# A change to a kernel

A Trainium2 kernel in Tile for eight cores. Each change is traced through the code before it is run; then its result is given, and at the end why.

## The inputs

From the reference program:

~~~python
D_MODEL = 1024
BATCH = 1
SEQ = 512
DEPTH = 1
DEC_BATCH = 1
DEC_SEQ = 2048
PAST_LEN = 128
HEAD_DIM = 64
N_Q_HEADS = 8
N_KV_HEADS = 2
GQA_GROUP = N_Q_HEADS // N_KV_HEADS
D_ATTN = N_Q_HEADS * HEAD_DIM
D_KV = N_KV_HEADS * HEAD_DIM
WINDOW = 128
BLOCK = 128
POOL_WINDOWS = (2, 4, 8, 16)
N_POOL_GROUPS = len(POOL_WINDOWS)
D_POOL = 256
POOL_GROUP_DIM = D_POOL // N_POOL_GROUPS
D_HYENA = 256
HYENA_ORDER = 2
FILTER_BANDS = 16
FILTER_EMB = 1 + 2 * FILTER_BANDS
FILTER_HIDDEN = 64
N_FILTERS = 2 * HYENA_ORDER
DECAY_FAST_PCT = 0.3
DECAY_SLOW_PCT = 1.5
DECAY_TARGET = 1e-2
SHORT_CONV = 3
D_IN_PROJ = D_ATTN + 2 * D_KV + D_POOL + (HYENA_ORDER + 1) * D_HYENA
D_CAT = D_ATTN + D_POOL + D_HYENA
D_FF = 2816
FFN_CONV = 3
EPS = 1e-6
NEG_INF = -1e30
kernel_name = "hymba_style_bidir_hybrid_encoder"
~~~

The reference program's inputs, by name, type and shape, before any split over the cores:

~~~text
x_prompt: bfloat16 [1, 512, 1024]
x_sample: bfloat16 [1, 2048, 1024]
norm1_g: bfloat16 [1, 1024]
w_in: bfloat16 [1, 1024, 1792]
q_norm_g: bfloat16 [1, 64]
k_norm_g: bfloat16 [1, 64]
attn_sink: bfloat16 [1, 8]
pool_w: bfloat16 [1, 4, 64, 64]
pool_scale: bfloat16 [1, 256]
hy_conv_w: bfloat16 [1, 3, 768]
hy_conv_b: bfloat16 [1, 768]
filt_w1: bfloat16 [1, 33, 64]
filt_b1: bfloat16 [1, 64]
filt_freq1: bfloat16 [1, 64]
filt_w2: bfloat16 [1, 64, 64]
filt_b2: bfloat16 [1, 64]
filt_freq2: bfloat16 [1, 64]
filt_w3: bfloat16 [1, 64, 1024]
hy_bias: bfloat16 [1, 2, 256]
out_norm_g: bfloat16 [1, 1024]
w_out: bfloat16 [1, 1024, 1024]
norm2_g: bfloat16 [1, 1024]
w_ffn_in: bfloat16 [1, 1024, 5632]
ffn_conv_w: bfloat16 [1, 3, 5632]
ffn_conv_b: bfloat16 [1, 5632]
w_ffn_out: bfloat16 [1, 2816, 1024]
~~~

## The kernel

This version passes the check below. Parts that the changes do not touch are left out, as marked.

~~~python
from contextlib import ExitStack
import ml_dtypes
import numpy as np
import concourse.bass as bass
import concourse.tile as tile
from concourse import mybir
BF = mybir.dt.bfloat16
F32 = mybir.dt.float32
ALU = mybir.AluOpType
ACT = mybir.ActivationFunctionType
AX = mybir.AxisListType
GROUPS = [list(range(8))]
EPS = 1e-6
NEG = -1e30
LS, LP = 2048, 512
ZN = 321
NW1 = 4
def input_shard_spec():
    return {}
def _bf(a):
    return np.ascontiguousarray(np.asarray(a, np.float32).astype(ml_dtypes.bfloat16))
def _fft_tables(L):
# ... lines 23 to 33 left out
    def blocks(m):
        out = np.zeros((32, kk, 32))
        for c in range(c4):
            out[c * nn : c * nn + nn, :, c * nn : c * nn + nn] = m
        return out
# ... lines 39 to 68 left out
def _z_table():
    cols = []
    for L in (LS, LP):
        t = np.arange(L + 1, dtype=np.float64)
        bands = np.linspace(1e-4, 15, 16)
        ang = 2 * np.pi * t[:, None] * bands[None] / L
        cols.append(np.concatenate([(t / (L - 1))[:, None], np.cos(ang), -np.sin(ang)], 1))
    z = np.zeros((33, 8 * ZN))
    z[:, :2562] = np.concatenate(cols, 0).T
    return _bf(z.reshape(33, 8, ZN).transpose(1, 0, 2))
def _chan(p):
    return np.concatenate([h * 128 + 16 * p + np.arange(16) for h in range(2)])
# ... lines 81 to 141 left out
NCORE = 1152 + 672 + 32 + 4
def kernel(tc, ins, outs):
    nc = tc.nc
    TS, TP = _fft_tables(LS), _fft_tables(LP)
    SEQS = (("s", TS), ("p", TP))
# ... lines 147 to 172 left out
    A = {k: v[0] for k, v in ins.items()}
# ... lines 174 to 176 left out
    def evac(out, in_):
        alt[0] += 1
        if alt[0] % 2:
            nc.vector.tensor_copy(out, in_)
        else:
            nc.scalar.copy(out, in_)
    with ExitStack() as st:
        cp = st.enter_context(tc.sbuf_pool(name="cp", bufs=1, side="left"))
        wk = st.enter_context(tc.sbuf_pool(name="wk", bufs=2, side="left"))
# ... lines 186 to 190 left out
        def hb(name):
            return ph.tile([128, 512], F32, name=name, tag="hb")
        def hts(name):
            return ph.tile([128, 512], F32, name=name, tag="hb")[:].bitcast(BF)
        def big(name):
            return pb.tile([128, 512], F32, name=name, tag="big")
        def tps(name):
            return pt.tile([128, 1024], BF, name=name, tag="tps")
        def acc(name):
            return pa.tile([128, 512], F32, name=name, tag="acc")
        dma = nc.sync.dma_start
        dma2 = nc.scalar.dma_start
        SYNC = mybir.DependencyInfo(mybir.DependencyClass.Sync, mybir.DependencyReason.DATA)
        def gate(inst, dep):
            tc.add_manual_dep(inst.ins, dep.ins.name, SYNC, reason="paced load")
        cst = cp.tile([128, 4, 128], BF, name="cst")
        I = cst[:, 0, :]
        ONES = cst[:, 1, :]
        BD = cst[:, 2, :]
        nhalf = cp.tile([128, 1], F32, name="nhalf")
        nc.vector.memset(nhalf[:], -0.5)
        epst = cp.tile([128, 1], F32, name="epst")
        nc.vector.memset(epst[:], EPS)
        fj, fh, ff = ExitStack(), ExitStack(), ExitStack()
# ... lines 215 to 219 left out
        xo = [cp.tile([128, 1024], BF, name=f"xo{i}", tag=f"xo{i}") for i in range(2)]
        xpo = cp.tile([64, 1024], BF, name="xpo", tag="xpo")
        x96 = jp.tile([96, 1024], BF, name="x96")
        def dyn(src, off, n):
            return src[bass.ds(off, n), :]
        dma3 = nc.gpsimd.dma_start
        zs = fp.tile([33, ZN], BF, name="zs")
        FL = cp.tile([128, 4], BF, name="FL")
        g1b = jp.tile([128, 1024], BF, name="g1b")
        W = jp.tile([128, 8, 1792], BF, name="W")
        wv = w_in.rearrange("(k p) n -> p k n", p=128)
        fw1 = cp.tile([33, 64], BF, name="fw1")
        fcr = cp.tile([64, 4], BF, name="fcr")
        fw2 = cp.tile([64, 64], BF, name="fw2")
        core = cp.tile([128, NCORE], BF, name="core")
        def own(t):
            return t[bass.ds(pid, 1)].rearrange("o p f -> (o p) f")
# ... lines 237 to 256 left out
        tab["f1"] = cp.tile([128, 2, 2 * KH], BF, name="f1")
        tab["c5"] = cp.tile([KK, 2, H1], BF, name="c5")
        for n, T in SEQS:
            tab["w2" + n] = hy.tile([128, KH, 160], BF, name="w2" + n)
            tab["dec" + n] = fp.tile([128, T["nn"], 32], BF, name="dec" + n)
            tab["w3" + n] = hy.tile([128, KK + 1, 64], BF, name="w3" + n)
        def load_tab(key, eng=None):
            return (eng or dma)(out=tab[key][:], in_=dr[key][:])
        fw3 = cp.tile([64, 2, 2, 32], BF, name="fw3")
# ... lines 266 to 270 left out
        w2c = hp.tile([128, KH * 64], BF, name="w2c", tag="Vs")[:].rearrange("p (k c) -> p k c", c=64)
        dma(out=w2c, in_=dr["w2c"][:])
        hbias = cp.tile([1, 2, 2, 16], BF, name="hbias")
        dma(out=hbias[:], in_=A["hy_bias"].rearrange("o (h c) -> o h c", h=2)[:, :, bass.ds(pid * 16, 16)].unsqueeze(0))
        wcr = cp.tile([96, 3], BF, name="wcr")
        D = cp.tile([97, 3, 96], BF, name="D")
        cwv = A["hy_conv_w"].rearrange("j (m c) -> m c j", m=6)
        cbv = A["hy_conv_b"].rearrange("(m c) -> m c", m=6)
        for m in range(6):
            dma(out=wcr[16 * m : 16 * m + 16, :], in_=cwv[m][bass.ds(pid * 16, 16)], allow_slow_non_contiguous=True)
        dma(out=D[96:97, 1, :].rearrange("o (m c) -> o m c", m=6), in_=cbv[:, bass.ds(pid * 16, 16)].unsqueeze(0))
        dma(out=core[:], in_=own(dr["core"]))
        dma(out=W[:, :, 0:512], in_=wv[:, :, 0:512])
        zero = fp.tile([128, 512], BF, name="zero")
# ... lines 285 to 288 left out
        tw = cp.tile([1, 1], F32, name="tw")
        nc.scalar.activation(tw[:], nhalf[0:1, :], ACT.Sin)
        def rstd(out, ss, D_):
            P, w = out.shape
            nc.gpsimd.tensor_scalar(out, ss, 1.0 / D_, EPS, ALU.mult, ALU.add)
            return nc.gpsimd.tensor_tensor(out, out, nhalf[0:P, :].to_broadcast([P, w]), ALU.pow)
        def rms(x, P, D_, out, after=None):
            junk = wk.tile([128, 1024], BF, name="junk", tag="junk", bufs=1)
            ss = wk.tile([128, 1], F32, name="ss", tag="ss", bufs=4)
            sq_ = nc.scalar.activation(junk[0:P, 0 : x.shape[-1]], x, ACT.Square, accum_out=ss[0:P, :])
            if after is not None:
                gate(sq_, after)
            return rstd(out, ss[0:P, :], D_)
        C_O, C_80 = 8, 272
        hT = jp.tile([128, 8, 352], BF, name="hT")
        def norm_T(x, P, c0, flag=None, dve=False):
            rs = wk.tile([128, 1], F32, name="rs", tag="rs", bufs=4)
            if dve:
                jd = wk.tile([128, 1024], BF, name="jd", tag="h2")
                nc.vector.tensor_tensor_reduce(jd[0:P, :], x, x, 1.0 / 1024, EPS, ALU.mult, ALU.add, rs[0:P, :])
                pw = nc.gpsimd.tensor_tensor(rs[0:P, :], rs[0:P, :], nhalf[0:P, :], ALU.pow)
            else:
                pw = rms(x, P, 1024, rs[0:P, :])
            if flag is not None:
                nc.vector.tensor_tensor(rs[0:P, :], rs[0:P, :], flag, ALU.mult)
            h2 = wk.tile([128, 1024], BF, name="h2", tag="h2")
            nc.vector.tensor_scalar(h2[0:P, :], x, rs[0:P, :], None, ALU.mult)
            hm = nc.vector.tensor_tensor(h2[0:P, :], h2[0:P, :], g1b[0:P, :], ALU.mult)
            ps = tps("hps")
            v = ps[:].rearrange("p (k t) -> p k t", k=8)
            for kb in range(8):
                nc.tensor.transpose(v[:, kb, 0:P], h2[0:P, kb * 128 : kb * 128 + 128], cst[0:P, 0, 0:P])
            P_ = min(P, 80) if flag is not None else P
            evac(hT[:, :, c0 : c0 + P_], v[:, :, 0:P_])
            if flag is not None:
                nc.scalar.copy(hT[:, :, 0:8], v[:, :, 80:88])
                nc.scalar.copy(hT[:, :, 264:272], v[:, :, 88:96])
            return pw, hm
        norm_T(xo[0][:], 128, C_O)
        h_1 = norm_T(xo[1][:], 128, C_O + 128)[1]
        last_pow, last_h = norm_T(x96[:], 96, C_80, FL[0:96, 2:3])
        fcf = cp.tile([64, 4], F32, name="fcf")
# ... lines 331 to 333 left out
        MAG = 12582912.0
        hsh = zs
        hmine = fp.tile([64, ZN], BF, name="hmine")
        for li, (wt, src) in enumerate(((fw1, zs), (fw2, hmine))):
            ps = hb("fl")
            nc.tensor.matmul(ps[0:64, 0:ZN], wt[:], src[:], start=True, stop=True)
            a = fp.tile([64, ZN], F32, name="fa", tag="fa")
            fa = nc.vector.tensor_scalar(a[:], ps[0:64, 0:ZN], fcf[:, 2 * li : 2 * li + 1], fcf[:, 2 * li + 1 : 2 * li + 2], ALU.add, ALU.mult)
            gate(fa, (h_1, last_h)[li])
            r = fp.tile([64, ZN], F32, name="fr", tag="fr")
            nc.vector.tensor_scalar(r[:], a[:], MAG, -MAG, ALU.add, ALU.add)
            nc.vector.tensor_tensor(a[:], a[:], r[:], ALU.subtract)
            sn = nc.scalar.activation(hmine[:], a[:], ACT.Sin, scale=float(2 * np.pi * 0.999999))
        gate(sn, last_pow)
        zh = fp.tile([64, 8 * ZN], BF, name="zh")
# ... lines 349 to 352 left out
        hs_s = jp.tile([128, 6, 256], BF, name="hs_s")
        hs_p = jp.tile([128, 6, 64], BF, name="hs_p")
        for m in range(6):
            ps = big("hy")
            cols = slice(1024 + 128 * m, 1152 + 128 * m)
            for kb in range(8):
                nc.tensor.matmul(ps[:, 0:256], W[:, kb, cols], hT[:, kb, C_O : C_O + 256], start=kb == 0, stop=kb == 7)
            for kb in range(8):
                nc.tensor.matmul(ps[:, 272:336], W[:, kb, cols], hT[:, kb, C_80 + 8 : C_80 + 72], start=kb == 0, stop=kb == 7)
            nc.vector.tensor_copy(hs_s[:, m, :], ps[:, 0:256])
            nc.scalar.copy(hs_p[:, m, :], ps[:, 272:336])
        UTs = {n: hy.tile([H1, 96 * T["nn"]], BF, name="UT" + n) for n, T in SEQS}
        U = {"s": hy.tile([97, 64 + LS], BF, name="Us"), "p": hy.tile([97, 64 + LP], BF, name="Up")}
        for n, T in SEQS:
            u, L = U[n], T["L"]
            nc.gpsimd.memset(u[0:96, 0:32], 0.0)
            nc.gpsimd.memset(u[0:96, 32 + L : 64 + L], 0.0)
            nc.gpsimd.memset(u[96:97, :], 1.0)
        uv = {n: U[n][0:96, 32 : 32 + T["L"]].rearrange("p (r t) -> p r t", r=8) for n, T in SEQS}
        with tc.collective(replica_groups=GROUPS, shared_outs=[uv["p"], uv["s"]], sems=2) as cc:
# ... lines 373 to 377 left out
        for c0, blk_, rep_ in ((0, 0, 2), (64, 1, 2), (128, 0, 1)):
            nc.gpsimd.tensor_copy(
                tab["w2s"][:, :, c0 : c0 + 32 * rep_].rearrange("p k (t c) -> p k t c", t=rep_),
                w2c[:, :, 32 * blk_ : 32 * blk_ + 32].unsqueeze(2).to_broadcast([128, KH, rep_, 32]))
        wcf = cp.tile([96, 3], F32, name="wcf")
        nc.gpsimd.tensor_copy(wcf[:], wcr[:])
        for j in range(3):
            nc.gpsimd.tensor_scalar(D[0:96, j, :], cst[0:96, 0, 0:96], wcf[:, j : j + 1], None, ALU.mult)
        vr = cp.tile([128, 64], BF, name="vr")
        vf = cp.tile([128, 64], F32, name="vf")
        kg, qg, psc, gO, nsk = vf[:, 0:1], vf[:, 1:2], vf[:, 2:4], vf[:, 4:12], vf[:, 12:24]
        nsl, isl = vf[:, 24:36], vr[:, 36:44]
        PW = cp.tile([128, 2, 128], BF, name="PW")
        nc.gpsimd.memset(PW[:], 0.0)
        nc.gpsimd.memset(vr[:], 0.0)
        goA = cp.tile([128, 512], BF, name="goA")
        cvr = at.tile([44, 4, 128], BF, name="cvr")
        def small_loads():
            for v in range(2):
                dma(out=vr[64 * v : 64 * v + 64, 0:1], in_=A["k_norm_g"].unsqueeze(1))
                dma(out=vr[64 * v : 64 * v + 64, 1:2], in_=A["q_norm_g"].unsqueeze(1))
                dma(out=vr[64 * v : 64 * v + 64, 20:24], in_=A["attn_sink"][4 * v : 4 * v + 4].unsqueeze(0).to_broadcast([64, 4]))
            dma(out=vr[:, 2:4], in_=A["pool_scale"].rearrange("(k p) -> p k", p=128), allow_slow_non_contiguous=True)
            dma(out=vr[:, 4:12], in_=A["out_norm_g"].rearrange("(k p) -> p k", p=128), allow_slow_non_contiguous=True)
            dma(out=vr[:, 12:20], in_=A["attn_sink"].unsqueeze(0).to_broadcast([128, 8]))
            dma(out=vr[:, 24:56], in_=dr["nsl"][:])
            dma(out=vr[:, 56:64], in_=A["norm2_g"].rearrange("(k p) -> p k", p=128), allow_slow_non_contiguous=True)
            nc.gpsimd.tensor_copy(vf[:], vr[:])
            nc.gpsimd.tensor_scalar(nsk, nsk, -1.0, None, ALU.mult)
            for g in range(4):
                s = (g % 2) * 64
                dma(out=PW[s : s + 64, g // 2, s : s + 64], in_=A["pool_w"][g])
            dma(out=goA[:], in_=A["out_norm_g"][0:512].unsqueeze(0).to_broadcast([128, 512]))
            dma(out=xpo[:], in_=dyn(xp, pid * 64, 64))
            dma(out=cvr[:, 0:3, :], in_=A["ffn_conv_w"].rearrange("j (m p) -> m j p", p=128))
            dma(out=cvr[:, 3, :], in_=A["ffn_conv_b"].rearrange("(m p) -> m p", p=128))
        def merge(*gens):
            live = [list(g) if isinstance(g, tuple) else [g, 1] for g in gens]
            while live:
                for g in list(live):
                    for _ in range(g[1]):
                        try:
                            next(g[0])
                        except StopIteration:
                            live.remove(g)
                            break
        Kf = {}
        hid2 = zh
        def filt_kt(n, T):
            nn = T["nn"]
            base = 0 if n == "s" else LS + 1
            kt = fp.tile([128, 64, nn], BF, name="kt" + n)
            for g in range(nn // 8):
# ... lines 431 to 436 left out
                nc.vector.tensor_tensor(
                    kt[:].rearrange("p (o c) n -> p n o c", o=2)[:, g * 8 : g * 8 + 8],
                    pv.rearrange("p a (o c) -> p a o c", o=2),
                    tab["dec" + n][:, g * 8 : g * 8 + 8, :].unsqueeze(2).to_broadcast([128, 8, 2, 32]),
                    ALU.mult,
                )
                yield
            nc.vector.tensor_tensor(kt[0:1, :, 0:1], kt[0:1, :, 0:1], hbias[:].rearrange("p o h c -> p (o h c)").unsqueeze(2), ALU.add)
            Kf[n] = hy.tile([128, KK, 2 * T["ng"]], BF, name="K" + n)
            Kf["t" + n] = kt[:].rearrange("p c n -> p (c n)")
        def step1(n, T, y1, src, rows, name):
            for c0, m_ in T["cc"]:
                ps = hb(name)
                pv = ps[:, 0 : m_ * KH].rearrange("p (c k) -> p c k", c=m_)
                for i in range(m_):
                    for q in range(4):
                        nc.tensor.matmul(pv[32 * q : 32 * q + 32, i, :], src[:, 32 * (c0 + i) : 32 * (c0 + i) + 32], tab["f1"][0:rows, q % 2, KH * (q // 2) : KH * (q // 2) + KH], start=True, stop=True)
                evac(y1[:, c0 : c0 + m_, :], pv)
                yield
        def step2(n, T, y1, pair, col, name):
            ng = T["ng"]
            pvs = [hb(name)[:, 0 : m_ * ng].rearrange("p (k c) -> p k c", k=m_) for _, m_ in pair]
            for i in range(pair[0][1]):
                for hf, (k0, m_) in enumerate(pair):
                    if i < m_:
                        kl = k0 + i - KH * hf
                        nc.tensor.matmul(pvs[hf][:, i, :], tab["w2" + n][64 * hf : 64 * hf + 64, kl, 32 * col : 32 * col + 128], y1[64 * hf : 64 * hf + 64, :, kl], start=True, stop=True)
            return pvs
        def filt_K(n, T, o):
            nn, ng = T["nn"], T["ng"]
            y1 = fp.tile([128, ng, KH], BF, name="ky" + n)
            yield from step1(n, T, y1, Kf["t" + n][:, 32 * nn * o : 32 * nn * (o + 1)], 128, "ks1")
            for pair in T["kc"]:
                for (k0, m_), pv in zip(pair, step2(n, T, y1, pair, 0, "ks2")):
                    evac(Kf[n][:, k0 : k0 + m_, ng * o : ng * (o + 1)], pv)
                yield
        kT = at.tile([128, 896], BF, name="kT")
        qT = at.tile([128, 4, 320], BF, name="qT")
        vt = at.tile([128, 7, 128], BF, name="vt")
        pu = at.tile([128, 2, 352], F32, name="pu")
        def proj():
            small_loads()
            OT = ((128, C_O), (128, C_O + 128), (64, C_80 + 8))
            mine = jp.tile([128, 704], BF, name="mine")
            mv = mine[:, 320:704].rearrange("p (t d) -> p t d", t=3)
            nc.gpsimd.memset(mv[64:128, 2, :], 0.0)
            pk = tps("kTp")
            for t, (P_, c0) in enumerate(OT):
                ps = big("kv")
                for kb in range(8):
                    mm = nc.tensor.matmul(ps[0:P_, 0:256], hT[:, kb, c0 : c0 + P_], W[:, kb, 512:768], start=kb == 0, stop=kb == 7)
                if t == 1:
                    for key in ("w2p", "c5", "w3s"):
                        gate(load_tab(key), mm)
                kvs = jp.tile([128, 256], F32, name="kvs", tag="kvs", bufs=3)
                nc.scalar.copy(kvs[0:P_, 0:128], ps[0:P_, 0:128])
                nc.scalar.copy(mv[0:P_, t, :], ps[0:P_, 128:256])
                ss = wk.tile([128, 2], F32, name="kss", tag="kss", bufs=3)
                jk = jp.tile([128, 64], F32, name="jk", tag="jk", bufs=1)
                for v in range(2):
                    kv_ = kvs[0:P_, 64 * v : 64 * v + 64]
                    nc.vector.tensor_tensor_reduce(jk[0:P_, :], kv_, kv_, 1.0 / 64, EPS, ALU.mult, ALU.add, ss[0:P_, v : v + 1])
                rk = wk.tile([128, 2], F32, name="rk", tag="rk", bufs=3)
                nc.scalar.activation(ss[0:P_, :], ss[0:P_, :], ACT.Sqrt)
                nc.vector.reciprocal(rk[0:P_, :], ss[0:P_, :])
                kn = jp.tile([128, 128], BF, name="kn", tag="kn", bufs=2)
                nc.vector.tensor_tensor(
                    kn[0:P_, :].rearrange("p (v d) -> p v d", v=2),
                    kvs[0:P_, 0:128].rearrange("p (v d) -> p v d", v=2),
                    rk[0:P_, :].unsqueeze(2).to_broadcast([P_, 2, 64]),
                    ALU.mult,
                )
# ... lines 509 to 511 left out
            KV = jp.tile([128, 8, 704], BF, name="KV")
# ... lines 513 to 529 left out
            for i, (P_, c0) in enumerate(((128, C_O), (128, C_O + 128), (64, C_80 + 8))):
                ps = big("q")
                for kb in range(8):
                    nc.tensor.matmul(ps[0:P_, :], hT[:, kb, c0 : c0 + P_], W[:, kb, 0:512], start=kb == 0, stop=kb == 7)
                qs = jp.tile([128, 512], F32, name="qs", tag="qs", bufs=2)
                nc.scalar.copy(qs[0:P_, :], ps[0:P_, :])
                sq = jp.tile([128, 512], F32, name="sq", tag="sq", bufs=1)
                nc.vector.tensor_tensor(sq[0:P_, :], qs[0:P_, :], qs[0:P_, :], ALU.mult)
                ss = wk.tile([128, 8], F32, name="qss", tag="qss")
                nc.vector.tensor_reduce(ss[0:P_, :], sq[0:P_, :].rearrange("p (h d) -> p h d", h=8), axis=AX.X, op=ALU.add)
                rq = wk.tile([128, 8], F32, name="rq", tag="rq")
                nc.scalar.activation(ss[0:P_, :], ss[0:P_, :], ACT.Sqrt, scale=1.0 / 64, bias=epst[0:P_, :])
                nc.vector.reciprocal(rq[0:P_, :], ss[0:P_, :])
                nc.vector.tensor_tensor(rq[0:P_, :], rq[0:P_, :], isl[0:P_, :], ALU.mult)
                qn = jp.tile([128, 512], BF, name="qn", tag="qn", bufs=2)
                nc.vector.tensor_tensor(
                    qn[0:P_, :].rearrange("p (g v d) -> p v g d", g=4, v=2),
                    qs[0:P_, :].rearrange("p (v g d) -> p v g d", v=2, g=4),
                    rq[0:P_, :].rearrange("p (v g) -> p v g", v=2).unsqueeze(3).to_broadcast([P_, 2, 4, 64]),
                    ALU.mult,
                )
                pq = tps("qTp")
                pv = pq[:, 0 : 4 * P_].rearrange("p (g t) -> p g t", g=4)
                for g in range(4):
# ... lines 554 to 556 left out
            for b in range(2):
                ps = big("pps")
                cols = slice(768 + 128 * b, 896 + 128 * b)
                for kb in range(8):
                    nc.tensor.matmul(ps[:, 0:352], W[:, kb, cols], hT[:, kb, :], start=kb == 0, stop=kb == 7)
                evac(pu[:, b, :], ps[:, 0:352])
                yield
        def load_w1(q):
            t = pools["f1"].tile([128, 8, 256], BF, name="W1", tag="W1")
            dma(out=t[:], in_=W1v[:, :, q % 2, q // 2, :])
            return t
        W1v = w1f.rearrange("(k p) (u m c) -> p k u m c", p=128, u=2, c=256)
        W2v = w2f.rearrange("(m k p) n -> m p k n", k=2, p=128)
        catT = cp.tile([128, 2816], BF, name="catT", tag="catT")[:, 0:2560].rearrange("p (k c) -> p k c", k=8)
        rpool = cp.tile([128, 3], F32, name="rpool")
        rhy = cp.tile([128, 3], F32, name="rhy")
        cs = {}
        def dwconv(n, T):
# ... lines 575 to 577 left out
            for g in range(nn // 8):
                ps = hb("dw")
                pv = ps[:, 0:384].rearrange("p (a c) -> p a c", a=4)
                for i in range(4):
                    for j in range(3):
                        for h in range(2):
                            s0 = 32 + g * 8 + 2 * i + h + j - 1
                            K_ = 97 if j == 1 else 96
# ... lines 586 to 589 left out
        def order(n, T, o):
            nn, ng = T["nn"], T["ng"]
            UT = UTs[n]
            Z = UT if o == 0 else cs["z" + n]
            y1 = hp.tile([128, ng, KH], BF, name=f"y1{n}")
            yield from step1(n, T, y1, Z, H1, "s1")
            V = hp.tile([128, 66 * ng], BF, name=f"V{n}", tag=f"V{n}")[:, 0 : KK * ng].rearrange("p (k c) -> p k c", c=ng)
            G = hp.tile([64, KK, ng], BF, name=f"G{n}")
# ... lines 598 to 608 left out
            G2 = hp.tile([KK, ng, 64], BF, name=f"G2{n}")
            Zn = hp.tile([H1, 32 * nn], BF, name=f"Z{n}")
# ... lines 611 to 623 left out
        def back(n, T):
            nn, L = T["nn"], T["L"]
            Z = cs["z" + n]
            cz = hp.tile([128, 66 * T["ng"]], BF, name="cz" + n, tag="V" + n)[0:32, 0:L]
# ... lines 628 to 638 left out
        TT = ((128, 0), (128, 128), (64, 256))
        def nonlocal_pools():
            fj.close()
            l0 = st.enter_context(tc.sbuf_pool(name="l0", bufs=1, side="left"))
            pools["l0"] = l0
            pools["WO"] = l0.tile([128, 8, 1024], BF, name="WO", tag="WO")
            pools["x2"] = [l0.tile([P_, 1024], F32, name=f"x2{i}") for i, (P_, _) in enumerate(TT)]
            pools["f1"] = st.enter_context(tc.sbuf_pool(name="f1", bufs=NW1, side="left"))
            pools["l1"] = fx.enter_context(tc.sbuf_pool(name="l1", bufs=1, side="left"))
            dma(out=pools["WO"][:], in_=w_out.rearrange("(k p) n -> p k n", p=128))
            W1.extend(load_w1(m) for m in range(NW1))
        def wo_part(i, P_, after=None, after1=None):
            WO, x2 = pools["WO"], pools["x2"]
            c0 = 128 * i
            xres = xo[i] if i < 2 else xpo
            for hf in range(2):
                hs = slice(512 * hf, 512 * hf + 512)
                ps = big("wo")
                for kb in range(4):
                    mm = nc.tensor.matmul(ps[0:P_, :], catT[:, kb, c0 : c0 + P_], WO[:, kb, hs], start=kb == 0, stop=kb == 3)
                    if after is not None:
                        gate(mm, after)
                        after = None
                nc.vector.tensor_tensor(x2[i][:, hs], ps[0:P_, :], xres[:, hs], ALU.add)
                ps = big("wop")
                for kb in range(4, 6):
                    nc.tensor.matmul(ps[0:P_, :], catT[:, kb, c0 : c0 + P_], WO[:, kb, hs], start=kb == 4, stop=kb == 5)
                tt = nc.vector.scalar_tensor_tensor(x2[i][:, hs], ps[0:P_, :], rpool[0:P_, i : i + 1], x2[i][:, hs], ALU.mult, ALU.add)
                if after1 is not None:
                    gate(tt, after1)
# ... lines 669 to 671 left out
        def attention():
            while "fp" not in cs:
                yield
            nonlocal_pools()
            l1, WO, x2 = pools["l1"], pools["WO"], pools["x2"]
            s2 = l1.tile([128, 2, 352], F32, name="s2", tag="s2")
            s4 = l1.tile([128, 2, 352], F32, name="s4")
            gp = nc.gpsimd
            gp.tensor_tensor(s2[:, :, 1:352], pu[:, :, 0:351], pu[:, :, 1:352], ALU.add)
            gp.tensor_tensor(s4[:, :, 2:351], s2[:, :, 1:350], s2[:, :, 3:352], ALU.add)
            s8 = l1.tile([128, 352], F32, name="s8")
            s16 = l1.tile([128, 352], F32, name="s16")
            gp.tensor_tensor(s8[:, 4:349], s4[:, 1, 2:347], s4[:, 1, 6:351], ALU.add)
            gp.tensor_tensor(s16[:, 8:345], s8[:, 4:341], s8[:, 12:349], ALU.add)
            pd = l1.tile([128, 2, 336], F32, name="pd")
            IC = core[:, 1152:1824].rearrange("p (b t) -> p b t", b=2)
            for (b, lo, src) in ((0, 0, s2[0:64, 0, 8:344]), (0, 64, s4[64:128, 0, 8:344]), (1, 0, s8[0:64, 8:344]), (1, 64, s16[64:128, 8:344])):
                gp.tensor_tensor(pd[lo : lo + 64, b, :], src, IC[lo : lo + 64, b, :], ALU.mult)
            pdb = l1.tile([128, 2, 336], BF, name="pdb")
            gp.tensor_tensor(pdb[:], pd[:], pu[:, :, 8:344], ALU.subtract)
            ysq = l1.tile([128, 2, 336], BF, name="ysq")
            def pool_mm():
                for b in range(2):
                    yield
                    ps = big("pw")
                    nc.tensor.matmul(ps[:, 0:336], PW[:, b, :], pdb[:, b, :], start=True, stop=True)
                    nc.scalar.activation(ysq[:, b, :], ps[:, 0:336], ACT.Square, scale=psc[:, b : b + 1])
                    for c0, n_, d0 in ((0, 256, 0), (272, 64, 256)):
                        nc.vector.tensor_scalar(catT[:, 4 + b, d0 : d0 + n_], ps[:, c0 : c0 + n_], psc[:, b : b + 1], gO[:, 4 + b : 5 + b], ALU.mult, ALU.mult)
# ... lines 701 to 707 left out
            ND = core[:, 0:1152].rearrange("p (i k) -> p i k", i=3)
            for i in range(3):
                yield
                nh = 8 if i < 2 else 4
                nq = 128
                sums = wk.tile([128, 8], F32, name="sums", tag="sums")
                nm = wk.tile([128, 8], F32, name="nm", tag="nm")
                po = acc("po")
                ov = po[:].rearrange("p (h d) -> p h d", h=8)
                k0 = 128 * i if i < 2 else 512
                for g in range(4):
                    if i < 2:
                        hs_ = (g, g + 4)
                        pss = [big("sc"), big("sc")]
                        for kv in range(2):
                            nc.tensor.matmul(pss[kv][:, 0:384], qT[64 * kv : 64 * kv + 64, g, 128 * i : 128 * i + 128], kT[64 * kv : 64 * kv + 64, k0 : k0 + 384], start=True, stop=True)
                    else:
                        hs_ = (g,)
                        pss = [big("sc")]
# ... lines 727 to 730 left out
                    for h, ps in zip(hs_, pss):
                        hc = h if i < 2 else 8 + h
                        sc = l1.tile([128, 384], F32, name="sc", tag="scs", bufs=3)
                        nc.vector.tensor_tensor_reduce(sc[:], ps[:, 0:384], ND[:, i, :], nsl[:, hc : hc + 1], nsk[:, hc : hc + 1], ALU.add, ALU.min, nm[:, h : h + 1])
                        P = l1.tile([128, 384], BF, name="P", tag="P", bufs=3)
                        nc.scalar.activation(P[:], sc[:], ACT.Exp, bias=nm[:, h : h + 1], scale=-1.0, accum_out=sums[:, h : h + 1])
                        Ps.append(P)
                    for h, P in zip(hs_, Ps):
                        kv = h // 4
                        pp = tps("PTp")
                        for j in range(3):
                            nc.tensor.transpose(pp[:, 128 * j : 128 * j + 128], P[:, 128 * j : 128 * j + 128], I)
                        PT = l1.tile([128, 384], BF, name="PT", tag="PT", bufs=3)
                        evac(PT[:], pp[:, 0:384])
                        if i < 2:
                            for j in range(3):
                                nc.tensor.matmul(ov[:, h, :], PT[:, 128 * j : 128 * j + 128], vt[:, i + j, 64 * kv : 64 * kv + 64], start=j == 0, stop=j == 2)
                        else:
                            for j in range(3):
                                for kv in range(2):
                                    nc.tensor.matmul(ov[64 * kv : 64 * kv + 64, h, :], PT[:, 128 * j + 64 * kv : 128 * j + 64 * kv + 64], vt[:, 4 + j, 64 * kv : 64 * kv + 64], start=j == 0, stop=j == 2)
                        yield
                es = wk.tile([128, 8], F32, name="es", tag="es")
                nc.vector.tensor_tensor(es[:, 0:nh], nm[:, 0:nh], nsk[:, 0:8] if i < 2 else nsk[:, 8:12], ALU.subtract)
                nc.scalar.activation(es[:, 0:nh], es[:, 0:nh], ACT.Exp)
                nc.vector.tensor_tensor(es[:, 0:nh], es[:, 0:nh], sums[:, 0:nh], ALU.add)
                nc.vector.reciprocal(es[:, 0:nh], es[:, 0:nh])
                if i < 2:
                    a = l1.tile([128, 512], F32, name="a", tag="a", bufs=2)
                    nc.vector.tensor_tensor(a[:].rearrange("p (h d) -> p h d", h=8), ov, es[:].unsqueeze(2).to_broadcast([128, 8, 64]), ALU.mult)
                    P_ = 128
                else:
                    a2 = l1.tile([128, 4, 64], BF, name="a2", tag="a2")
                    nc.vector.tensor_tensor(a2[:], ov[:, 0:4, :], es[:, 0:4].unsqueeze(2).to_broadcast([128, 4, 64]), ALU.mult)
                    a = l1.tile([128, 512], F32, name="a", tag="a", bufs=2)
                    nc.scalar.copy(a[0:64, 0:256].rearrange("p (h d) -> p h d", h=4), a2[0:64])
                    nc.scalar.copy(a[0:64, 256:512].rearrange("p (h d) -> p h d", h=4), a2[64:128])
                    P_ = 64
                rs = wk.tile([128, 1], F32, name="rs", tag="rs", bufs=4)
                rms(a[0:P_, :], P_, 512, rs[0:P_, :])
                an = l1.tile([128, 512], BF, name="an", tag="an", bufs=2)
                nc.vector.scalar_tensor_tensor(an[0:P_, :], a[0:P_, :], rs[0:P_, :], goA[0:P_, :], ALU.mult, ALU.mult)
                pp = tps("aT")
                av = pp[:, 0 : 4 * P_].rearrange("p (k t) -> p k t", k=4)
                for kb in range(4):
                    nc.tensor.transpose(av[:, kb, :], an[0:P_, 128 * kb : 128 * kb + 128], cst[0:P_, 0, 0:P_])
                evac(catT[:, 0:4, 128 * i : 128 * i + P_], av)
                yield
# ... lines 779 to 782 left out
        def chain(*gens):
            for g in gens:
                yield from g
        def close_fp():
            ff.close()
            cs["fp"] = 1
            yield
        def both(*gens):
            live = list(gens)
            while live:
                for g in list(live):
                    try:
                        yield next(g)
                    except StopIteration:
                        live.remove(g)
# ... lines 798 to 812 left out
        )
        WO, x2 = pools["WO"], pools["x2"]
        cT = {"s": cp.tile([128, 2, 256], BF, name="cTs"), "p": cp.tile([128, 2, 64], BF, name="cTp")}
        with tc.collective(replica_groups=GROUPS, shared_outs=[cT["p"][:], cT["s"][:]], sems=2) as cc:
# ... lines 817 to 823 left out
        fcv = cp.tile([128, 4, 44], F32, name="fcv")
        pp = tps("cvt")
        cv4 = pp[:, 0:176].rearrange("p (j m) -> p j m", j=4)
        for j in range(4):
# ... lines 828 to 833 left out
        W2 = [fb.tile([128, 2, 1024], BF, name=f"W2_{m}") for m in range(11)]
        actS = fb.tile([128, 22, 256], BF, name="actS")
        hS = fb.tile([128, 8, 258], BF, name="hS")
        hC = fb.tile([128, 8, 66], BF, name="hC")
        W1g = {}
        def load_group(q0, t):
            for j in range(t.shape[-1] // 256):
                W1.append(t[:, :, 256 * j : 256 * j + 256])
                W1g[q0 + j] = dma(out=W1[-1], in_=W1v[:, :, (q0 + j) % 2, (q0 + j) // 2, :])
        W1[:] = [t[:] for t in W1]
        for q0, w in ((4, 1024), (8, 1024)):
            load_group(q0, fb.tile([128, 8, w], BF, name=f"W1b{q0}", tag=f"W1b{q0}"))
        load_group(12, fb.tile([128, 8, 1024], BF, name="W1b12", tag="W1b12"))
        load_group(16, fb.tile([128, 8, 512], BF, name="W1b16", tag="W1b16"))
        for n, c0, tiles in (("s", 0, ((0, 128, 0), (1, 128, 128))), ("p", 256, ((2, 64, 0),))):
            n_ = cT[n].shape[-1]
            sq = l0x.tile([128, 2, 256], BF, name="csq", tag="csq")
            nc.vector.tensor_tensor(sq[:, :, 0:n_], cT[n][:], cT[n][:], ALU.mult)
            for b in range(2):
                nc.scalar.activation(catT[:, 6 + b, c0 : c0 + n_], cT[n][:, b, :], ACT.Copy, scale=gO[:, 6 + b : 7 + b])
            ps = big("cn")
            for i, P_, o_ in tiles:
                for b in range(2):
                    nc.tensor.matmul(ps[0:P_, i : i + 1], sq[:, b, o_ : o_ + P_], ONES[:, 0:1], start=b == 0, stop=b == 1)
            P_, ia, ib = tiles[0][1], tiles[0][0], tiles[-1][0] + 1
            nc.vector.tensor_copy(rhy[0:P_, ia:ib], ps[0:P_, ia:ib])
            rstd(rhy[0:P_, ia:ib], rhy[0:P_, ia:ib], 256)
        fps.close()
        pf = st.enter_context(tc.psum_pool(name="pf", bufs=4))
        def x2_done(i, after=None):
            P_, c0 = TT[i]
            for hf in range(2):
                ps = pf.tile([128, 512], F32, name="wo2", tag="ff")
                for kb in range(6, 8):
                    nc.tensor.matmul(ps[0:P_, :], catT[:, kb, c0 : c0 + P_], WO[:, kb, 512 * hf : 512 * hf + 512], start=kb == 6, stop=kb == 7)
                nc.vector.scalar_tensor_tensor(x2[i][:, 512 * hf : 512 * hf + 512], ps[0:P_, :], rhy[0:P_, i : i + 1], x2[i][:, 512 * hf : 512 * hf + 512], ALU.mult, ALU.add)
            rs = wk.tile([128, 1], F32, name="rs", tag="rs", bufs=4)
            if i == 1:
                jd = wk.tile([128, 1024], BF, name="jd", tag="h2")
                nc.vector.tensor_tensor_reduce(jd[:], x2[i][:], x2[i][:], 1.0 / 1024, EPS, ALU.mult, ALU.add, rs[:])
                return rs, nc.gpsimd.tensor_tensor(rs[:], rs[:], nhalf[:], ALU.pow)
            return rs, rms(x2[i][:], P_, 1024, rs[0:P_, :], after)
        def norm2(i, rs, dst, first=None):
            P_ = TT[i][0]
            h = wk.tile([128, 1024], BF, name="h", tag="h2")
            nc.scalar.activation(h[0:P_, :], x2[i][:], ACT.Copy, scale=rs[0:P_, :])
            ps = tps("h2ps")
            v = ps[:].rearrange("p (k t) -> p k t", k=8)
            for kb in range(8):
                tr = nc.tensor.transpose(v[:, kb, 0:P_], h[0:P_, kb * 128 : kb * 128 + 128], cst[0:P_, 0, 0:P_])
            if first is not None:
                nc.vector.tensor_tensor(first[0], v[:, :, first[1] : first[1] + 1], vf[:, 56:64].unsqueeze(2), ALU.mult)
            nc.vector.tensor_tensor(dst, v[:, :, 0:P_], vf[:, 56:64].unsqueeze(2).to_broadcast([128, 8, P_]), ALU.mult)
            return tr
        HM = core[:, 1824:1856].rearrange("p (r e) -> p r e", r=8)
        def edges(name, cols, sel, dst):
            ne = sel.stop - sel.start
            ed = cols
            if type(cols) is tuple:
                ed = cp.tile([128, 8, ne], BF, name="ed" + name)
                for e, c in enumerate(cols):
                    nc.vector.tensor_copy(ed[:, :, e : e + 1], c)
            E = cp.tile([128, 8, 8 * ne], BF, name="E" + name)
            with tc.collective(replica_groups=GROUPS, shared_outs=[E[:]], sems=1) as cc:
                i1 = cc.remote_dma_broadcast_einops(E[:], ed[:].rearrange("p k e -> p (k e)"), remote_sem=cc.sems[0], repeat="R p f -> S p R f")
                cc.wait_inc(cc.sems[0], i1, acquire=[E[:]])
            def finish():
                em = cp.tile([128, 8, 8, ne], F32, name="em" + name)
                nc.vector.tensor_tensor(em[:], E[:].rearrange("p r (k e) -> p r k e", e=ne), HM[:, :, sel].unsqueeze(2).to_broadcast([128, 8, 8, ne]), ALU.mult)
                hE = cp.tile([128, 8, ne], BF, name="hE" + name)
                with nc.allow_low_precision("one nonzero term per sum"):
                    r = nc.vector.tensor_reduce(hE[:].rearrange("p k e -> p (k e)"), em[:].rearrange("p r k e -> p (k e) r"), axis=AX.X, op=ALU.add)
                dst(hE)
                return r
            return finish
        rs0, _ = x2_done(0)
        rs1, pw2 = x2_done(1)
        eda = cp.tile([128, 8, 2], BF, name="eda")
        tr0 = norm2(0, rs0, hS[:, :, 1:129], (eda[:, :, 1:2], 0))
        norm2(1, rs1, hS[:, :, 129:257], (eda[:, :, 0:1], 127))
        def put_a(hE):
            nc.vector.tensor_copy(hS[:, :, 0:258:257], hE[:])
        fin_a = edges("a", eda, slice(0, 2), put_a)
        gate(nc.scalar.activation(tw[:], nhalf[0:1, :], ACT.Gelu), pw2)
        ea = fin_a()
        for _ in wo_part(2, 64, tr0, ea):
            pass
        rs2, _ = x2_done(2, ea)
        for q in range(9, 18):
            gate(W1g[q], ea)
        def ffn_in(m, h, n, act):
            outs_ = []
            for u_ in range(2):
                ps = pf.tile([128, 512], F32, name="ff", tag="ff")
                w1t = W1[2 * (m // 2) + u_][:, :, 128 * (m % 2) : 128 * (m % 2) + 128]
                for kb in range(8):
                    mk = nc.tensor.matmul(ps[:, 0 : n + 2], w1t[:, kb, :], h[:, kb, :], start=kb == 0, stop=kb == 7)
                c_ = m + 22 * u_
                t = fb.tile([128, 256], F32, name=f"t{u_}", tag=f"t{u_}", bufs=2)[:, 0:n]
                nc.scalar.activation(t, ps[:, 1 : n + 1], ACT.Identity, bias=fcv[:, 3, c_ : c_ + 1], scale=fcv[:, 1, c_ : c_ + 1])
                nc.vector.scalar_tensor_tensor(t, ps[:, 0:n], fcv[:, 0, c_ : c_ + 1], t, ALU.mult, ALU.add)
                t2 = fb.tile([128, 256], BF, name=f"tb{u_}", tag=f"tb{u_}", bufs=3)[:, 0:n]
                nc.vector.scalar_tensor_tensor(t2, ps[:, 2 : n + 2], fcv[:, 2, c_ : c_ + 1], t, ALU.mult, ALU.add)
                outs_.append(t2)
            gl = fb.tile([128, 256], BF, name="gl", tag="gl", bufs=3)[:, 0:n]
            nc.scalar.activation(gl, outs_[0], ACT.Gelu)
            nc.vector.tensor_tensor(act[:, m, :], gl, outs_[1], ALU.mult)
            return mk
        def put_b(hE):
            nc.vector.tensor_copy(hC[:, :, 0:66:65], hE[:])
        for m in range(22):
            if m == 2:
                norm2(2, rs2, hC[:, :, 1:65])
                w2l = []
                load_group(18, pools["l0"].tile([128, 8, 1024], BF, name="W1w", tag="WO"))
                for k in range(11):
                    w2l.append(dma(out=W2[k][:], in_=W2v[k]))
                fin_b = edges("b", (hC[:, :, 64:65], hC[:, :, 1:2]), slice(2, 4), put_b)
            if m == 16:
                fin_b()
            mk = ffn_in(m, hS, 256, actS)
            if 4 <= m < 15:
                gate(w2l[m - 4], mk)
            if m == 2:
                for q in range(18, 22):
                    gate(W1g[q], mk)
        osts = outs[1][0].rearrange("(r i p) n -> i p r n", r=8, i=2)
        ostp = outs[0][0].rearrange("(r p) n -> p r n", r=8)
        def fo_sample(a, i, c0, w, y, after=None):
            hs = slice(c0, c0 + w)
            ps = big("fo")
            for m in range(22):
                mm = nc.tensor.matmul(ps[:, 0:w], a[:, m, 0:128], W2[m // 2][:, m % 2, hs], start=m == 0, stop=m == 21)
                if m == 0 and after is not None:
                    gate(mm, after)
            nc.vector.tensor_tensor(y, ps[:, 0:w], x2[i][:, hs], ALU.add)
        def fo_prompt(c0, w, y):
            ps = big("fo")
            for c in range(w // 128):
                for m in range(22):
                    nc.tensor.matmul(ps[:, 64 * c : 64 * c + 64], W2[m // 2][:, m % 2, c0 + 128 * c : c0 + 128 * c + 128], actC[:, m, :], start=m == 0, stop=m == 21)
            yt = fb.tile([128, 256], BF, name="yt", tag="yt", bufs=2)[:, 0 : w // 2]
            nc.vector.tensor_copy(yt, ps[:, 0 : w // 2])
            ps = tps("yT")[:, 0:w]
            for c in range(w // 128):
                nc.tensor.transpose(ps[0:64, 128 * c : 128 * c + 128], yt[:, 64 * c : 64 * c + 64], I)
            nc.vector.tensor_tensor(y, ps[0:64, :], x2[2][:, c0 : c0 + w], ALU.add)
        actC = cp.tile([128, 2816], BF, name="actC", tag="catT")[:, 0:1408].rearrange("p (m c) -> p m c", m=22)
        y0 = cp.tile([128, 1024], BF, name="y0", tag="xo0")
        y1 = cp.tile([128, 1024], BF, name="y1", tag="xo1")
        y2 = cp.tile([64, 1024], BF, name="y2", tag="xpo")
        yv = (y0, y1, y2)
        def gather(pieces, slots, after):
            with tc.collective(replica_groups=GROUPS, shared_outs=slots, sems=len(pieces)) as cc:
                for j, (i, c0, w) in enumerate(pieces):
                    y = yv[i][:, c0 : c0 + w]
                    if i < 2:
                        fo_sample(actS[:, :, 128 * i : 128 * i + 128], i, c0, w, y)
                    else:
                        fo_prompt(c0, w, y)
                    inc = cc.remote_dma_broadcast_einops(slots[j], y, remote_sem=cc.sems[j], repeat="R p f -> S p R f")
                    cc.wait_inc(cc.sems[j], inc, acquire=[slots[j]])
                    dma(out=(osts[i] if i < 2 else ostp)[:, :, c0 : c0 + w], in_=slots[j])
                    for m in after[j]:
                        ffn_in(m, hC, 64, actC)
        for m in range(4):
            ffn_in(m, hC, 64, actC)
        gather(
            [(0, c0, 256) for c0 in (0, 256, 512, 768)],
            [pools["f1"].tile([128, 8, 256], BF, name=f"Y{c0}", tag="W1")[:] for c0 in (0, 256, 512, 768)],
            ((4, 5, 6), (7, 8, 9), (10, 11, 12), (13, 14)),
        )
        Y1 = fb.tile([128, 8, 1024], BF, name="Y1", tag="W1b4")
        Yp = fb.tile([128, 8, 1024], BF, name="Yp", tag="W1b8")
        gather(
            [(1, 0, 512), (1, 512, 512), (2, 0, 256), (2, 256, 256), (2, 512, 256), (2, 768, 256)],
            [Y1[:, :, 0:512], Y1[:, :, 512:1024], *[Yp[0:64, :, c0 : c0 + 256] for c0 in (0, 256, 512, 768)]],
            (range(15, 19), range(19, 22), (), (), (), ()),
        )
~~~

## The check

Each version is built for the chip and then run in the instruction-level simulator with its race detector on. The run must end, and the outputs must be finite and agree with the reference within bounds. A version can fail by a data race, a semaphore race, a deadlock, NaN or inf, wrong values, a read of memory that it has not written, or a refusal by the build. The simulator fills memory that was never written with NaN and refuses most reads of bytes that still belong to an earlier tile. Tile gives a tile its slot at its first write; tiles of one tag take their slots in the order in which the code first writes them, while other ready work may be reordered; a deadlock over slots is found when the kernel is built.

## Change 1, to the kernel above

~~~diff
--- before.py
+++ after.py
@@ -870,21 +870,33 @@
             rs = wk.tile([128, 1], F32, name="rs", tag="rs", bufs=4)
             if i == 1:
                 jd = wk.tile([128, 1024], BF, name="jd", tag="h2")
-                nc.vector.tensor_tensor_reduce(jd[:], x2[i][:], x2[i][:], 1.0 / 1024, EPS, ALU.mult, ALU.add, rs[:])
-                return rs, nc.gpsimd.tensor_tensor(rs[:], rs[:], nhalf[:], ALU.pow)
+                ss = wk.tile([128, 1], F32, name="ss", tag="ss", bufs=4)
+                nc.scalar.activation(jd[:, 0:512], x2[i][:, 0:512], ACT.Square, scale=1.0 / 32, accum_out=ss[:])
+                nc.vector.tensor_tensor_reduce(jd[:, 512:1024], x2[i][:, 512:1024], x2[i][:, 512:1024], 1.0 / 1024, EPS, ALU.mult, ALU.add, rs[:])
+                return rs, nc.gpsimd.scalar_tensor_tensor(rs[:], rs[:], ss[:], nhalf[:], ALU.add, ALU.pow)
             return rs, rms(x2[i][:], P_, 1024, rs[0:P_, :], after)
         def norm2(i, rs, dst, first=None):
             P_ = TT[i][0]
             h = wk.tile([128, 1024], BF, name="h", tag="h2")
-            nc.scalar.activation(h[0:P_, :], x2[i][:], ACT.Copy, scale=rs[0:P_, :])
-            ps = tps("h2ps")
-            v = ps[:].rearrange("p (k t) -> p k t", k=8)
+            if i == 1:
+                nc.scalar.activation(h[:, 0:512], x2[i][:, 0:512], ACT.Copy, scale=rs[:])
+                nc.vector.tensor_scalar(h[:, 512:1024], x2[i][:, 512:1024], rs[:], None, ALU.mult)
+                ps = pf.tile([128, 512], F32, name="h2pf", tag="ff")[:].bitcast(BF)
+            else:
+                nc.scalar.activation(h[0:P_, :], x2[i][:], ACT.Copy, scale=rs[0:P_, :])
+                ps = tps("h2ps")[:]
+            v = ps.rearrange("p (k t) -> p k t", k=8)
             for kb in range(8):
                 tr = nc.tensor.transpose(v[:, kb, 0:P_], h[0:P_, kb * 128 : kb * 128 + 128], cst[0:P_, 0, 0:P_])
             if first is not None:
                 nc.vector.tensor_tensor(first[0], v[:, :, first[1] : first[1] + 1], vf[:, 56:64].unsqueeze(2), ALU.mult)
-            nc.vector.tensor_tensor(dst, v[:, :, 0:P_], vf[:, 56:64].unsqueeze(2).to_broadcast([128, 8, P_]), ALU.mult)
-            return tr
+            def put():
+                if i == 0:
+                    for kb in range(8):
+                        nc.scalar.activation(dst[:, kb, :], v[:, kb, :], ACT.Copy, scale=vf[:, 56 + kb : 57 + kb])
+                else:
+                    nc.vector.tensor_tensor(dst, v[:, :, 0:P_], vf[:, 56:64].unsqueeze(2).to_broadcast([128, 8, P_]), ALU.mult)
+            return tr, put
         HM = core[:, 1824:1856].rearrange("p (r e) -> p r e", r=8)
         def edges(name, cols, sel, dst):
             ne = sel.stop - sel.start
@@ -909,8 +921,10 @@
         rs0, _ = x2_done(0)
         rs1, pw2 = x2_done(1)
         eda = cp.tile([128, 8, 2], BF, name="eda")
-        tr0 = norm2(0, rs0, hS[:, :, 1:129], (eda[:, :, 1:2], 0))
-        norm2(1, rs1, hS[:, :, 129:257], (eda[:, :, 0:1], 127))
+        tr0, put0 = norm2(0, rs0, hS[:, :, 1:129], (eda[:, :, 1:2], 0))
+        tr0, put1 = norm2(1, rs1, hS[:, :, 129:257], (eda[:, :, 0:1], 127))
+        put0()
+        put1()
         def put_a(hE):
             nc.vector.tensor_copy(hS[:, :, 0:258:257], hE[:])
         fin_a = edges("a", eda, slice(0, 2), put_a)
@@ -943,7 +957,7 @@
             nc.vector.tensor_copy(hC[:, :, 0:66:65], hE[:])
         for m in range(22):
             if m == 2:
-                norm2(2, rs2, hC[:, :, 1:65])
+                norm2(2, rs2, hC[:, :, 1:65])[1]()
                 w2l = []
                 load_group(18, pools["l0"].tile([128, 8, 1024], BF, name="W1w", tag="WO"))
                 for k in range(11):
@@ -1006,7 +1020,7 @@
         Y1 = fb.tile([128, 8, 1024], BF, name="Y1", tag="W1b4")
         Yp = fb.tile([128, 8, 1024], BF, name="Yp", tag="W1b8")
         gather(
-            [(1, 0, 512), (1, 512, 512), (2, 0, 256), (2, 256, 256), (2, 512, 256), (2, 768, 256)],
-            [Y1[:, :, 0:512], Y1[:, :, 512:1024], *[Yp[0:64, :, c0 : c0 + 256] for c0 in (0, 256, 512, 768)]],
-            (range(15, 19), range(19, 22), (), (), (), ()),
+            [(1, 0, 512), (1, 512, 512), (2, 0, 256), (2, 256, 256), (2, 512, 256), (2, 768, 128), (2, 896, 128)],
+            [Y1[:, :, 0:512], Y1[:, :, 512:1024], *[Yp[0:64, :, c0 : c0 + w] for c0, w in ((0, 256), (256, 256), (512, 256), (768, 128), (896, 128))]],
+            (range(15, 19), range(19, 22), (), (), (), (), ()),
         )
~~~

### Trace

1. The diff, hunk by hunk.
 - `x2_done`, i == 1: the sum of squares is split. ACT squares columns 0:512 into `jd` and accumulates into a new `ss` (pool `wk`, tag "ss"); DVE reduces columns 512:1024 into `rs`; one GpSimd `scalar_tensor_tensor` replaces the `tensor_tensor` pow.
 - `norm2`: for i == 1, ACT and DVE each scale half of `h`, and the transposes go to a `pf` bank (tag "ff", bitcast) instead of `tps`. The last evacuation becomes a closure `put`, on ACT in eight pieces for i == 0.
 - Callers: `tr0` now holds the second call's transpose; `put0()` and `put1()` run after both calls.
 - m == 2: `norm2(2, ...)[1]()`.
 - Final `gather`: the piece (2, 768, 256) becomes two of 128 columns, so seven pieces, slots, sems and `after` entries.

2. Is the split norm arithmetically the same? ACT computes (x/32)^2 = x^2/1024 summed over 512 columns. DVE starts from EPS and adds x^2/1024 over the other 512. GpSimd then forms (rs + ss) pow nhalf, and nhalf is -0.5 by its memset. The result is (mean + EPS)^-0.5 with EPS counted once. The scale matches the old 1.0 / 1024, so the values agree.

3. Are the operands of the GpSimd instruction legal? `rs`, `ss` and `nhalf` are SBUF [128,1] F32 and none is in PSUM. In-place output on `rs` touches one element per partition, each owned by the same core. GpSimd already runs add-type and pow ops here. The Trainium skill does not say whether GpSimd accepts `scalar_tensor_tensor`; no printed line shows it on that engine, so some build risk remains. Its producers are ACT (`ss`) and DVE (`rs`), cross-engine tracked reads, for which Tile emits the waits.

4. Slots in `wk`. Tag "ss" has bufs=4 and the same shape and dtype as in `rms`. Uses near here are `x2_done(0)`, this one and `x2_done(2)`: each is consumed by its pow before four more are written. Tag "h2" has the pool's 2 slots, with first writes in order `jd`, h(0), h(1). `jd` has no reader, so h(1) needs only its two writers done. Those writers depend on x2[1], not on h(1). No cycle.

5. Do both halves of `h` and `jd` get written before being read? `h[:, 0:512]` is written by ACT and `h[:, 512:1024]` by DVE. Transposes kb 0..3 read columns 0..511, kb 4..7 read 512..1023. All 1024 are covered, and the two writers are disjoint. The DVE instruction reads F32 `x2` and pointer scalar `rs`, both starting at partition 0, so the quadrant hang condition does not arise.

6. The `pf` bank. The pool has 4 slots of [128,512] F32 = 2048 bytes, one bank each. `x2_done(0)` takes slots 1 and 2, `x2_done(1)` 3 and 4, and `h2pf` is the fifth, reusing the first "wo2". That tile's last reader is the DVE `scalar_tensor_tensor` into x2[0], which `h2pf` does not block. The bitcast gives 1024 bf16, and 8 × 128 = 1024, so kb = 7 ends at column 1024 exactly. `hts` uses the same `[:].bitcast(BF)` form on such a tile.

7. Could stale written-bits from the fp32 matmuls corrupt the bf16 transposes? The Trainium skill (PSUM) says a transpose of 2-byte elements never accumulates and overwrites; an even count with unit step starting on a 4-byte boundary places every element. Each block is 128 elements, 256 bytes apart. The next user of the bank begins with `start=kb == 6` or `start=kb == 0`, which overwrites too. Closed.

8. Deferred `put`: can a tile be reclaimed first? For i == 0, `v` lives in `tps`. Between it and `put0()` the second `norm2` allocates in PSUM only from `pf`, so no `tps` tile is demanded. For i == 1, `put1()` precedes `x2_done(2)`'s two "ff" tiles. Closures capture each call's own `i`, `v`, `dst`, `P_`; the later call does not rebind them.

9. `put0` indices: kb = 0 reads `v[:, 0, :]` and scale `vf[:, 56:57]`, writing hS[:, 0, 1:129]; kb = 4 uses column 60; kb = 7 uses 63, the last of 64. Every slice is 128 wide. A per-partition scale with `ACT.Copy` on ACT is the form used for `catT[:, 6 + b]`. bf16 reads from PSUM are legal for ACT. `vf` was filled by `small_loads` well before.

10. Is there a bank conflict between ACT in `put0` and DVE's `first` read of the same `h2ps` bank? The skill says read against read of one bank by two engines collides. Tile serializes any same-bank pair of engines within a tensor, and both use the same tile. `put1` and the i == 1 `first` read are both DVE. Different live tiles hold different banks.

11. `eda`: column 1 is written in call 0 and column 0 in call 1, both before `edges` sends it; neither moved into `put`. hS columns 1:129 and 129:257 come from the puts, 0 and 257 from `put_a`: all 258 before `ffn_in` reads. The memory of `hS` is covered.

12. Gates: does the new `tr0` make a cycle? `wo_part(2, 64, tr0, ea)` gates its first matmul on call 1's last transpose. That needs `rs1`, h(1) and a free `pf` slot, none of which depends on `wo_part(2)`. `pw2` is still the GpSimd instruction and depends on no Gelu. ACT's new Square, Copy pieces and the tw Gelu have no backward wait.

13. `norm2(2, ...)[1]()`: the else branch, P_ = 64, `v[:, :, 0:64]` into hC[:, :, 1:65]; the put runs before `edges("b", ...)` reads hC. Closed.

14. The split piece: seven pieces, slots 256+256+256+128+128 = 1024 for the prompt preceded by two for sample rows, seven slots; `after` has range, range and five (), seven. `sems=len(pieces)` gives indices 0..6, one per transfer, so no shared wait. In `fo_prompt(896, 128, y)`, w // 128 = 1: ps[:, 0:64], yt 64 wide, one transpose to [64,128], and x2[2][:, 896:1024]. W2 columns end at 1024. y2 and `Yp` slices are disjoint. The tag "yt" rotates two slots, read by the transpose only. One more semaphore is small against the 256 on the core, of which some are reserved, though the total in use is not printed.

15. Weighing: no place yields a wrong value, unwritten read, race or cycle. The riskiest new access is the `h2pf` bank borrowed from "ff", closed by its one-bank size and release of the first "wo2" before it. What remains is acceptance by the builder of the GpSimd instruction and of a seventh semaphore. The forecast is a pass.

Verdict before the run: it passes the check (chance of passing: 81 in 100).

### Result

The version was refused by the build.

~~~text
ValueError: I-3250: Engine Pool is invalid for TensorScalarPtr instruction. Must be DVE. A scalar_tensor_tensor runs only on the Vector engine (DVE), and the compiler refuses the program. Use nc.vector.scalar_tensor_tensor
~~~

## Trying a fix

Step 3 left this open as build risk. The message's `TensorScalarPtr` on `Engine Pool` is the one `nc.gpsimd.scalar_tensor_tensor` over `rs`, `ss` and `nhalf` in `x2_done`; every other printed one is already on `nc.vector`. A repair keeps the split sum and forms add and pow with Pool instructions that the kernel already uses.

~~~diff
--- before.py
+++ after.py
@@ -874,5 +874,6 @@
                 nc.scalar.activation(jd[:, 0:512], x2[i][:, 0:512], ACT.Square, scale=1.0 / 32, accum_out=ss[:])
                 nc.vector.tensor_tensor_reduce(jd[:, 512:1024], x2[i][:, 512:1024], x2[i][:, 512:1024], 1.0 / 1024, EPS, ALU.mult, ALU.add, rs[:])
-                return rs, nc.gpsimd.scalar_tensor_tensor(rs[:], rs[:], ss[:], nhalf[:], ALU.add, ALU.pow)
+                nc.gpsimd.tensor_tensor(rs[:], rs[:], ss[:], ALU.add)
+                return rs, nc.gpsimd.tensor_tensor(rs[:], rs[:], nhalf[:], ALU.pow)
             return rs, rms(x2[i][:], P_, 1024, rs[0:P_, :], after)
         def norm2(i, rs, dst, first=None):
~~~

Two Pool `tensor_tensor` instructions, add then pow, give the same (rs + ss) to the power -0.5, and `pw2` is still the pow. Both work on [128,1] F32 in SBUF, each core on its own partitions, with the order kept by the dependence on `rs`. No tile or semaphore is added. What remains is a fault that the refusal hid: the borrowed "ff" bank, the deferred evacuations or the seventh piece. A pass is likely. Chance of passing: 84 in 100.

The patched version passed the check.

The run confirms that the build accepts the two `tensor_tensor` lines and that the patched version passes as a whole; it was not run on a chip. The patch cures the fault and adds no order beyond the read of `rs` that the sum needs. It gives up only the fused instruction. Moving that to `nc.vector`, as the message suggests, is untried here with `ALU.pow`.

## Why change 1 failed

A `scalar_tensor_tensor` runs only on the Vector engine; the rule comes from the message. The engine prefix alone decides it, whatever the shapes, dtypes and values, so the refusal comes on every schedule and before any simulation. Before the change, this branch of `x2_done` used `nc.gpsimd.tensor_tensor` with `ALU.pow`, a form that builds there.

On a chip. The build refuses this version, so no program exists and nothing reaches a chip.

The trace in hindsight. Step 3 went wrong in its weight rather than its facts. It saw that no printed line shows `scalar_tensor_tensor` on GpSimd, called that "some build risk", then went on. It had leaned on "GpSimd already runs add-type and pow ops here", as if legality belonged to the ALU operation. The message shows that it belongs to the instruction as well, not only to its ALU operations.

The printed code held a hint: the uses in `wo_part`, `attention`, `x2_done` and `ffn_in` are all `nc.vector.scalar_tensor_tensor`, while, apart from `memset`, `nc.gpsimd` and its alias `gp` compute there only with `tensor_tensor`, `tensor_scalar` and `tensor_copy`. That is suggestive, not proof. Step 15 named this instruction as what remained but still forecast a pass.

The other doubt there, a seventh semaphore, is not a fault under this check: the patched version keeps the seven pieces. Of the deciding steps, 2, 6, 8, 12 and 14 hold, and the patched version keeps the changes they cover. Step 4 errs in a detail: in `rms` the reader of `ss` is the `tensor_scalar` in `rstd`, not the pow, and the slot argument holds all the same.

To carry over. When a change merges two operations into one fused instruction, check that its engine accepts that instruction, not only its ALU operations. Here `scalar_tensor_tensor` is Vector-only, while `tensor_tensor` with add and with pow builds on GpSimd.
